# A change to a kernel

A Trainium2 kernel in raw Bass. Each change is traced through the code before it is run; then its result is given, and at the end why.

## The inputs

From the reference program:

~~~python
D_MODEL = 1024
BATCH = 1
SEQ = 512
DEPTH = 2
N_A_LAYERS = DEPTH // 2
N_B_LAYERS = DEPTH - N_A_LAYERS
CONV_WIDTH = 3
N_HEADS = 16
HEAD_DIM = D_MODEL // N_HEADS
N_KV_HEADS = 4
GQA_GROUP = N_HEADS // N_KV_HEADS
CMP_BLOCK = 32
CMP_STRIDE = 16
CMP_HIDDEN = 4 * HEAD_DIM
SEL_BLOCK = 64
SEL_TOP = 16
WINDOW = 512
Q_BLOCK = 128
N_EXPERTS = 16
N_GROUPS = 4
EXPERTS_PER_GROUP = N_EXPERTS // N_GROUPS
TOP_K = 2
D_FF_EXPERT = D_MODEL // 2
ALPHA = (2 * DEPTH) ** 0.25
BETA = (8 * DEPTH) ** -0.25
LN_EPS = 1e-5
NEG = -1e30
FORCE = 1e9
kernel_name = "hybrid_shortconv_nsa_yoco_moe"
_drawn_inputs = setup_inputs
def setup_inputs(seed: int = 0) -> dict:
    key = jax.random.key(seed)
    ks = jax.random.split(key, 24)
    f32 = jnp.float32
    D = D_MODEL
    nrm = lambda k, shape, s: jax.random.normal(k, shape, f32) * s
    gate_pattern = jnp.repeat(jnp.array([0.0, 0.0, 1.0, 0.0, 0.0, 1.0], f32), D)
    return {
        "x": nrm(ks[0], (BATCH, SEQ, D), 1.0),
        "c": nrm(ks[1], (BATCH, D), 1.0),
        "ada_w": nrm(ks[2], (DEPTH, D, 6 * D), 0.1 * D ** -0.5),
        "ada_b": gate_pattern[None, :] + nrm(ks[3], (DEPTH, 6 * D), 0.02),
        "ln_g": 1.0 + nrm(ks[4], (DEPTH, 2, D), 0.02),
        "ln_b": nrm(ks[5], (DEPTH, 2, D), 0.02),
        "conv_w_in": nrm(ks[6], (N_A_LAYERS, D, 3 * D), D ** -0.5),
        "conv_w": nrm(ks[7], (N_A_LAYERS, CONV_WIDTH, D), CONV_WIDTH ** -0.5),
        "conv_b": nrm(ks[8], (N_A_LAYERS, D), 0.02),
        "conv_w_out": nrm(ks[9], (N_A_LAYERS, D, D), BETA * D ** -0.5),
        "w_kv": nrm(ks[10], (D, 6 * N_KV_HEADS * HEAD_DIM), D ** -0.5),
        "cmp_pe": nrm(ks[11], (2, CMP_BLOCK, HEAD_DIM), 0.02),
        "cmp_w1": nrm(ks[12], (2, CMP_BLOCK * HEAD_DIM, CMP_HIDDEN), (CMP_BLOCK * HEAD_DIM) ** -0.5),
        "cmp_b1": nrm(ks[13], (2, CMP_HIDDEN), 0.02),
        "cmp_w2": nrm(ks[14], (2, CMP_HIDDEN, HEAD_DIM), CMP_HIDDEN ** -0.5),
        "cmp_b2": nrm(ks[15], (2, HEAD_DIM), 0.02),
        "w_qg": nrm(ks[16], (N_B_LAYERS, D, N_HEADS * HEAD_DIM + 3 * N_HEADS), D ** -0.5),
        "b_g": nrm(ks[17], (N_B_LAYERS, 3 * N_HEADS), 0.02),
        "w_o": nrm(ks[18], (N_B_LAYERS, N_HEADS * HEAD_DIM, D), BETA * (N_HEADS * HEAD_DIM) ** -0.5),
        "router_w": nrm(ks[19], (D, N_EXPERTS), D ** -0.5),
        "router_bias": nrm(ks[20], (N_EXPERTS,), 0.01),
        "w_gu": nrm(ks[21], (DEPTH, N_EXPERTS, D, 2 * D_FF_EXPERT), D ** -0.5),
        "w_down": nrm(ks[22], (DEPTH, N_EXPERTS, D_FF_EXPERT, D), BETA * D_FF_EXPERT ** -0.5),
    }
def setup_inputs(seed=0):
    import zlib
    import numpy as np
    out = dict(_drawn_inputs(seed))
    spreads = {}
    factors = {'cmp_pe': 13.681, 'cmp_b1': 5.288, 'cmp_b2': 4.704, 'b_g': 26.675}
    for name, (base, spread) in spreads.items():
        noise = np.random.default_rng([zlib.crc32(name.encode()), seed]).standard_normal(out[name].shape)
        drawn = base * np.exp(spread * noise) if base else spread * noise
        out[name] = __import__('jax').numpy.asarray(drawn.astype(out[name].dtype))
    for name, factor in factors.items():
        out[name] = (out[name] * factor).astype(out[name].dtype)
    return out
~~~

## The kernel

This version passes the check below. Parts that the changes do not touch are left out, as marked.

~~~python
from contextlib import ExitStack
import concourse.bass as bass
from concourse import mybir
F32 = mybir.dt.float32
F32R = mybir.dt.float32r
BF16 = mybir.dt.bfloat16
U32 = mybir.dt.uint32
ALU = mybir.AluOpType
ACT = mybir.ActivationFunctionType
AX_X = mybir.AxisListType.X
P = 128
BANK = 512
D = 1024
SEQ = 512
DEPTH = 2
KD = D // P
TT = SEQ // P
# ... lines 18 to 20 left out
NE, NG, EPG, FF = 16, 4, 4, 512
# ... lines 22 to 33 left out
def hybrid_trunk(nc, x, c, ada_w, ada_b, ln_g, ln_b, conv_w_in, conv_w, conv_b, conv_w_out,
# ... lines 35 to 57 left out
    with ExitStack() as ctx:
# ... lines 59 to 63 left out
        def at(name, shape, dt, offset):
            return nc.alloc_sbuf_tensor_at(name, shape, dt, offset=offset)
# ... lines 66 to 72 left out
        class Count:
            pool = {}
            def __init__(self, name, total=0):
                if name not in Count.pool:
                    Count.pool[name] = [sem(name), 0]
                self.sem, self.base = Count.pool[name]
                Count.pool[name][1] += total
            def at(self, value):
                return self.sem, self.base + value
# ... lines 82 to 85 left out
        KB = 1024
        X0 = region(16416)
        U0 = region(32 * KB)
        V0 = region(32 * KB)
        S0 = region(40 * KB + 128)
        A0 = region(12 * KB)
        rows = at("rows", [P, 3, D], F32, A0)
        ident = new("ident", [P, P], F32)
        identb = new("identb", [P, P], BF16)
        ones_col = new("ones_col", [P, 1], F32)
# ... lines 96 to 109 left out
        bcol = new("bcol", [P, KD], F32)
        rbias = new("rbias", [P, NE], F32)
        xt = at("xt", [P, TT, D], F32, X0)
        z = at("z", [P, 4, SEQ + 2], F32, X0)
# ... lines 114 to 119 stand in the diff
        acc = at("acc", [P, 2, D], F32, S0 + 16 * KB)
        bias0 = at("bias0", [P, D], F32, S0 + 24 * KB)
        modrow = at("modrow", [P, D], F32, S0 + 28 * KB)
        ada2 = at("ada2", [P, NADA, D], F32, w_lo_at)
        acc2 = at("acc2", [P, 4, D], F32, X0)
        us = at("us", [P, 2, D], F32, S0 + 32 * KB)
        arow = at("arow", [P, D], F32, S0)
        brow = at("brow", [P, D], F32, S0 + 4 * KB)
        mod_r = at("mod_r", [4 * KD, P], F32, S0 + 21 * KB)
        ytmp = at("ytmp", [P, 2, BANK], F32, S0 + 17 * KB)
        small_rows = at("small_rows", [P, P], F32, U0)
        bank = [ctx.enter_context(nc.psum_tensor(f"bank{i}", [P, BANK], F32)) for i in range(8)]
# ... lines 132 to 141 left out
        dve_step = sem("dve_step")
# ... lines 143 to 156 left out
        def row(key):
            return rows[:, row_slot(key), :]
# ... lines 159 to 163 left out
        def load_block(sp, b, src):
            if b >= NRAW:
                sp.wait_ge(blk_used, b - NRAW + 1)
            sp.dma_start(shape_block(raw[:, b % NRAW, :], src), src).then_inc(raw_in[b % NRAW], 16)
        def split_hi(act, b):
# ... lines 169 to 171 left out
            nc.scalar.activation(w_hi[:, b % NSPLIT, :], raw[:, b % NRAW, :], ACT.Copy).then_inc(hi_done, 1)
        def split_lo(dve, b):
            dve.wait_ge(hi_done, b + 1)
            s = b % NRAW
            nc.vector.tensor_tensor(w_lo[:, s, :], raw[:, s, :], w_hi[:, b % NSPLIT, :].bitcast(F32),
                                    ALU.subtract).then_inc(lo_done, 1)
        def mm3(o, lh, ll, rh, rl, start, stop):
            nc.tensor.matmul(o, lh, rl, start=start, stop=False)
            nc.tensor.matmul(o, ll, rh, start=False, stop=False)
            return nc.tensor.matmul(o, lh, rh, start=False, stop=stop)
        def link(eng, count, step, ins):
            ins.then_inc(step, 1)
            count[0] += 1
            eng.wait_ge(step, count[0])
        dve_n = [0]
        def small_loads(eng):
            eng.wait_ge(small_clear, 1)
            half_swap = cmp_pe.rearrange("i (a h) d -> (i a) h d", h=2)
            for dst, src in (
# ... lines 191 to 198 left out
                eng.dma_start(dst, src).then_inc(small_in, 16)
        N_SMALL = 8
        def constants(pool):
            nc.gpsimd.memset(ident[:], 0.0).then_inc(const_step, 1)
# ... lines 203 to 209 left out
            nc.gpsimd.tensor_copy(identb[:], ident[:]).then_inc(const_step, 1)
# ... lines 211 to 220 left out
        class AdaPass:
            def __init__(self, j0, j1, ring, accs, bias, row_, n_ring, n_acc):
                self.j0, self.j1, self.ring, self.accs, self.bias, self.row = j0, j1, ring, accs, bias, row_
                self.n_ring, self.n_acc = n_ring, n_acc
                n = j1 - j0
                self.loaded = [Count(f"ada{j0}_in{i}", 16 * n * KD // n_ring) for i in range(n_ring)]
                self.cleared = Count("ada_cleared", n if bias is None else 1)
                self.bias_in, self.mac = Count(f"ada{j0}_bias_in", 16 * n), Count("ada_mac", n * KD)
                self.summed, self.row_made, self.stored = (Count("mod_sum", n), Count("mod_row", 2 * n),
                                                           Count("mod_stored", 16 * n))
# ... lines 231 to 255 left out
        def row_load(pool, key):
            kind, l, v = key
            if kind == "mod":
                j = mod_order.index((l, v))
                mod_stored(pool, j)
                src = scratch["mods"][j, :]
            else:
                src = (ln_g if kind == "g" else ln_b)[l, v]
            if row_count(key):
                pool.wait_ge(row_used[row_slot(key)], row_count(key))
            pool.dma_start(row(key), src.partition_broadcast(P)).then_inc(row_in[row_slot(key)], 16)
# ... lines 267 to 270 left out
        def ada_macs(dve, s, t0, n):
            for t in range(t0, min(t0 + n, (s.j1 - s.j0) * KD)):
# ... lines 273 to 283 left out
                nc.vector.scalar_tensor_tensor(out=a, in0=s.ring[:, t % s.n_ring, :], scalar=silu_c[:, k:k + 1],
                                               in1=a if k or s.bias is None else s.bias[:], op0=ALU.mult,
                                               op1=ALU.add).then_inc(s.mac.sem, 1)
        def mod_sums(pe, s, j, banks):
# ... lines 288 to 291 left out
            for h in range(2):
                m = nc.tensor.matmul(banks[h][0:1, :], ones_col[:, 0:1],
                                     s.accs[:, n % s.n_acc, h * BANK:(h + 1) * BANK], start=True, stop=True)
            m.then_inc(s.summed.sem, 1)
        def mod_rows(act, s, j, banks):
            n = j - s.j0
            act.wait_ge(*s.summed.at(n + 1))
            if n >= 1:
                act.wait_ge(*s.stored.at(16 * n))
            dst = s.row[0:1, n % s.n_acc, :] if s.bias is None else s.row[0:1, :]
            for h in range(2):
                nc.scalar.activation(dst[:, h * BANK:(h + 1) * BANK], banks[h][0:1, :],
                                     ACT.Copy).then_inc(s.row_made.sem, 1)
        class Turn:
            def __init__(self, ready=None, banks=(4, 5, 6, 7)):
                self.banks = banks
                self.ready = ready or Count("turn_ready", TT)
                self.turned = Count("turn_turned", 2 * TT)
                self.hi, self.lo = Count("turn_hi", 2 * TT), Count("turn_lo", 2 * TT)
        def turn_pe(pe, s, src, i):
            pe.wait_ge(*s.ready.at(i + 1))
            for h in range(2):
                n = 2 * i + h
                if n >= 4:
                    pe.wait_ge(*s.lo.at(n - 3))
                for q in range(4):
                    t = nc.tensor.transpose(bank[s.banks[n % 4]][:, q * P:(q + 1) * P],
                                            src[:, (4 * h + q) * P:(4 * h + q + 1) * P], ident[:])
                t.then_inc(s.turned.sem, 1)
        def turn_act(act, s, dst_hi, i):
            for h in range(2):
                n = 2 * i + h
                act.wait_ge(*s.turned.at(n + 1))
# ... lines 325 to 330 stand in the diff
                dve.wait_ge(*s.hi.at(n + 1))
                part = (slice(None), slice(4 * h, 4 * h + 4), slice(i * P, (i + 1) * P))
                nc.vector.tensor_tensor(dst_lo[part], bank[s.banks[n % 4]][:].rearrange("p (k t) -> p k t", k=4),
                                        dst_hi[part].bitcast(F32), ALU.subtract).then_inc(s.lo.sem, 1)
        def modulate(dve, s, l, sc, sh, i):
# ... lines 336 to 338 left out
            if i >= 2:
                dve.wait_ge(*s.turned.at(2 * (i - 1)))
# ... lines 341 to 344 left out
            m = nc.vector.tensor_tensor(u, u, row(("mod", l, sh)), ALU.add).then_inc(s.ready.sem, 1)
            if i == TT - 1:
                dve.wait_ge(*s.ready.at(TT))
                row_free(dve, ("mod", l, sc), ("mod", l, sh))
        class Norm:
            def __init__(self, l, w):
                self.l, self.w, self.gate = l, w, ("mod", l, (G1, G2)[w])
                (self.stat, self.root, self.coef, self.norm, self.gain, self.done) = (
                    Count("ln_" + n, TT) for n in ("stat", "root", "coef", "norm", "gain", "done"))
        def norm_stats(dve, s, i):
            for h in range(2):
                b = nc.vector.bn_stats(ln_stat[:, i, 6 * h:6 * h + 6], xt[:, i, h * BANK:(h + 1) * BANK])
                b.then_inc(dve_step, 1)
                dve_n[0] += 1
            dve.wait_ge(dve_step, dve_n[0])
# ... lines 360 to 370 left out
        def norm_apply(act, s, i):
            act.wait_ge(*s.coef.at(i + 1))
            nc.scalar.activation(xt[:, i, :], xt[:, i, :], ACT.Identity, bias=ln_mv[:, i, 4:5],
                                 scale=ln_mv[:, i, 3:4]).then_inc(s.norm.sem, 1)
        def norm_gain(dve, s, i):
            if i == 0:
                wait_row(dve, ("g", s.l, s.w))
            dve.wait_ge(*s.norm.at(i + 1))
            nc.vector.tensor_tensor(xt[:, i, :], xt[:, i, :], row(("g", s.l, s.w)), ALU.mult).then_inc(s.gain.sem, 1)
            if i == TT - 1:
                dve.wait_ge(*s.gain.at(TT))
# ... lines 382 to 389 left out
        def norm_shift(pool, s, i):
            if i == 0:
                wait_row(pool, ("b", s.l, s.w))
            pool.wait_ge(*s.gain.at(i + 1))
            nc.gpsimd.tensor_tensor(xt[:, i, :], xt[:, i, :], row(("b", s.l, s.w)), ALU.add).then_inc(s.done.sem, 1)
            if i == TT - 1:
                pool.wait_ge(*s.done.at(TT))
                row_free(pool, ("b", s.l, s.w))
        norms = {(l, w): Norm(l, w) for l in range(DEPTH) for w in range(2)}
        turn_u, turn_moe0, turn_x, turn_q, turn_moe1 = (
            Turn(), Turn(norms[0, 0].norm, (0, 1, 2, 3)), Turn(norms[0, 1].done), Turn(),
            Turn(norms[1, 0].norm, (0, 1, 2, 7)))
        class Proj:
            def __init__(self, tag, b0, banks):
                self.banks = banks
                self.b0, self.mm, self.res = b0, Count("proj_mm", 2 * (TT - 1)), Count("proj_gated", 2 * TT)
        def proj_pe(pe, s, b0, free):
            for n in range(2):
                for kh in range(2):
# ... lines 409 to 416 left out
                    for i in range(TT):
                        if n == 1 and kh == 0 and i == TT - 1:
                            pe.wait_ge(*moes[0].pre.at(1))
# ... lines 420 to 427 left out
        def proj_residual(dve, s, ln, n, i):
# ... lines 429 to 439 left out
            nc.vector.scalar_tensor_tensor(out=xt[:, i, h], in0=xt[:, i, h], scalar=ALPHA, in1=y,
                                           op0=ALU.mult, op1=ALU.add).then_inc(s.res.sem, 1)
        conv_c, conv_z, conv_t, conv_v, conv_hi, conv_lo = (sem("conv_" + n) for n in ("c", "z", "t", "v", "hi", "lo"))
# ... lines 443 to 477 left out
        def conv_act(act):
            for b in range(N_CIN):
                g, kh = b // 2, b % 2
                half, part = g // 3, g % 3
                if kh == 1:
                    if part == 0:
                        for m in range(4):
# ... lines 485 to 487 left out
                            else:
                                act.wait_ge(*turn_u.turned.at(2 * TT))
                            nc.scalar.activation(ct[:, m, :], bank[m][:], ACT.Copy).then_inc(conv_c, 1)
# ... lines 491 to 497 left out
                    if part == 2:
                        for m in range(4):
                            q = 4 * half + m
                            act.wait_ge(conv_v, q + 1)
                            nc.scalar.activation(v_hi[:, q, :], ct[:, m, :], ACT.Copy).then_inc(conv_hi, 1)
# ... lines 503 to 508 left out
        def conv_dve(dve):
            for b in range(N_CIN):
# ... lines 511 to 526 left out
                if kh == 1 and part == 1:
                    for tap in (1, 0):
                        for m in range(4):
# ... lines 530 to 532 left out
                            t = nc.vector.scalar_tensor_tensor(
                                out=ct[:, m, :], in0=z[:, m, tap:tap + SEQ],
                                scalar=small[:, C_CW + 8 * tap + q:C_CW + 8 * tap + q + 1], in1=ct[:, m, :],
                                op0=ALU.mult, op1=ALU.add)
                            t.then_inc(dve_step, 1)
                            dve_n[0] += 1
                        dve.wait_ge(dve_step, dve_n[0])
                if kh == 1 and part == 2:
                    for m in range(4):
                        q = 4 * half + m
                        dve.wait_ge(conv_hi, q + 1)
                        nc.vector.tensor_tensor(v_lo[:, q, :], ct[:, m, :], v_hi[:, q, :].bitcast(F32),
                                                ALU.subtract).then_inc(conv_lo, 1)
# ... lines 546 to 560 stand in the diff
            split_lo(dve, b0 + NSPLIT)
            dve.wait_ge(*s.logit.at(1))
            nc.vector.tensor_copy(mod_cols[:].rearrange("p i k -> p (i k)"), bank[s.proj_banks[7]][:, 0:4 * KD]
                                  ).then_inc(s.pre.sem, 1)
            dve.wait_ge(*s.pre.at(1))
            dve.wait_ge(*s.pre_in.at(16 * 7))
            sc, sh, g, b = (mod_cols[:, i, :] for i in range(4))
            link(dve, dve_n, dve_step, nc.vector.scalar_tensor_tensor(out=acol[:], in0=sc, scalar=1.0, in1=g,
                                                                      op0=ALU.add, op1=ALU.mult))
            link(dve, dve_n, dve_step, nc.vector.scalar_tensor_tensor(out=bcol[:], in0=sc, scalar=1.0, in1=b,
# ... lines 571 to 576 stand in the diff
            nc.vector.scalar_tensor_tensor(out=arow[:], in0=row(("mod", l, SC2)), scalar=1.0, in1=row(("g", l, 0)),
                                           op0=ALU.add, op1=ALU.mult).then_inc(s.pre.sem, 1)
            link(dve, dve_n, dve_step, nc.vector.scalar_tensor_tensor(
                out=us[:, 0, :], in0=row(("mod", l, SC2)), scalar=1.0, in1=row(("b", l, 0)), op0=ALU.add, op1=ALU.mult))
            dve.wait_ge(*s.pre.at(4))
            row_free(dve, ("mod", l, SC2))
            nc.vector.tensor_tensor(brow[:], us[:, 0, :], brow[:], ALU.add).then_inc(s.pre.sem, 1)
            dve.wait_ge(x_back, 16 * TT * times)
# ... lines 585 to 592 stand in the diff
                if i >= 1:
                    norm_coef(dve, ln, i - 1)
                dve.wait_ge(*proj.res.at(TT + i + 1))
# ... lines 596 to 606 stand in the diff
            for v in (SC2, SH2):
                mod_stored(pool, mod_order.index((l, v)))
            row_load(pool, ("mod", l, SC2))
            row_load(pool, ("g", l, 0))
# ... lines 611 to 613 left out
            for i, src in enumerate((scratch["mods"][mod_order.index((l, SC2)), :],
                                     scratch["mods"][mod_order.index((l, SH2)), :], ln_g[l, 0], ln_b[l, 0])):
                pool.dma_start(mod_r[KD * i:KD * (i + 1), :], src.rearrange("(k p) -> k p", p=P)).then_inc(s.pre_in.sem, 16)
            pool.dma_start(rw[:], router_w.rearrange("(k p) n -> p k n", p=P)).then_inc(s.pre_in.sem, 16)
            pool.dma_start(rbias[:], router_bias.partition_broadcast(P)).then_inc(s.pre_in.sem, 16)
            row_load(pool, ("mod", l, G1))
            for i in range(TT):
                u = us[:, i % 2, :]
                pool.wait_ge(*s.ln0.norm.at(i + 1))
                pool.wait_ge(*s.pre.at(5))
                if i >= 2:
                    pool.wait_ge(*s.u_out[i % 2].at(16))
# ... lines 626 to 639 stand in the diff
        sg = at("sg", [P, FF], F32, V0 + 8 * KB)
        hh = at("hh", [P, FF], F32, V0 + 10 * KB)
        ye = at("ye", [P, 2, D], F32, V0 + 12 * KB)
        xe_hi = at("xe_hi", [P, 2, KD, P], F32R, S0)
        xe_lo = at("xe_lo", [P, 2, KD, P], F32R, S0 + 8 * KB)
        ht_hi = at("ht_hi", [P, 4, P], F32R, S0 + 16 * KB)
        ht_lo = at("ht_lo", [P, 4, P], F32R, S0 + 18 * KB)
        yg = at("yg", [P, 2 * TT, D], F32, U0)
        rat = [R0]
        def rnew(name, shape, dt=F32):
            n = 1
            for s in shape[1:]:
                n *= s
            here = rat[0]
            rat[0] += (n * (2 if dt == BF16 else 4) + 31) // 32 * 32
            assert rat[0] <= S0 + 30 * KB
# ... lines 656 to 663 stand in the diff
        oh1 = rnew("oh1", [P, TT, NE])
        oh2 = rnew("oh2", [P, TT, NE])
        pos = rnew("pos", [P, TT, NE])
        pairs = rnew("pairs", [P, TT * NG, 6])
# ... lines 668 to 678 left out
        longest_u = rnew("longest_u", [P, 1], U32)
        class Moe:
            def __init__(self, l):
                self.l, self.b0, self.ln, self.ln0 = l, B_MOE[l], norms[l, 1], norms[l, 0]
# ... lines 683 to 692 stand in the diff
                    "oh_made", "tok_mm", "tok_made", "xg_turned", "xe_hi_made", "xe_lo_made", "sg_made", "h_made",
                    "h_turned", "ht_hi_made", "ht_lo_made", "y_made")}
                (self.oh_made, self.tok_mm, self.tok_made, self.xg_turned, self.xe_hi_made, self.xe_lo_made,
                 self.sg_made, self.h_made, self.h_turned, self.ht_hi_made, self.ht_lo_made, self.y_made) = each.values()
                self.y_w1, self.res = Count("moe_y_w1", TT), Count("moe_res", TT)
                self.turn = (turn_moe0, turn_moe1)[l]
                self.u_out = [Count(f"moe_u_out{i}", 32) for i in range(2)]
                self.xg_in = [Count(f"moe_xg_in{i}", 8 * NE) for i in range(2)]
                self.y_out = [Count(f"moe_y_out{i}", 8 * NE) for i in range(2)]
                self.yg_in = [Count(f"moe_yg_in{i}", 32) for i in range(TT)]
        moes = [Moe(l) for l in range(DEPTH)]
        def bc(ap, shape, axis):
# ... lines 705 to 720 stand in the diff
            pe.wait_ge(*s.pre_in.at(16 * 7))
            nc.tensor.transpose(bank[s.proj_banks[7]][:, 0:4 * KD], mod_r[:], ident[0:4 * KD, 0:4 * KD]
# ... lines 723 to 733 stand in the diff
            V = nc.vector
            full, grp = [P, TT, NE], [P, TT, NG]
            dve.wait_ge(*s.logit.at(2))
            lg = bank[s.proj_banks[4]][:, 0:TT * NE].rearrange("p (i e) -> p i e", e=NE)
            go(V.tensor_reduce(col[:, 0, :], lg, AX_X, ALU.max))
            V.tensor_tensor(aff[:], lg, bc(col[:, 0, :], full, 2), ALU.subtract).then_inc(s.exp_in.sem, 1)
            dve.wait_ge(*s.expd.at(1))
            go(V.tensor_reduce(col[:, 1, :], aff[:], AX_X, ALU.add))
            go(V.reciprocal(col[:, 1, :], col[:, 1, :]))
            go(V.tensor_tensor(aff[:], aff[:], bc(col[:, 1, :], full, 2), ALU.mult))
            go(V.tensor_tensor(bia[:], aff[:], bc(rbias[:], full, 1), ALU.add))
# ... lines 745 to 763 left out
            V.tensor_tensor(chosen[:], oh1[:], oh2[:], ALU.add).then_inc(s.chose.sem, 1)
# ... lines 765 to 771 left out
            dve.wait_ge(*s.posd.at(1))
            go(V.tensor_copy(pos[:], bank[5][:, 0:TT * NE].rearrange("p (i e) -> p i e", e=NE)))
            go(V.tensor_scalar(tmp[:], chosen[:], -4096.0, 4096.0, ALU.mult, ALU.add))
            V.tensor_tensor(posm[:, 0:NE, :].rearrange("p e i -> p i e"), tmp[:], pos[:], ALU.add).then_inc(s.listed.sem, 1)
        def places_dve(dve, s):
            def go(ins):
                link(dve, dve_n, dve_step, ins)
# ... lines 779 to 787 left out
            V.tensor_reduce(longest[:], bank[5][:, TT * NE:(TT + 1) * NE], AX_X, ALU.max).then_inc(s.listed.sem, 1)
# ... lines 789 to 791 left out
            def go(ins):
                link(dve, dve_n, dve_step, ins)
# ... lines 794 to 800 left out
        def places_pe(pe, s):
            pe.wait_ge(*s.chose.at(1))
# ... lines 803 to 807 left out
            m.then_inc(s.posd.sem, 1)
        def after(eng, semaphore, value):
            if not isinstance(value, int) or value > 0:
                if isinstance(semaphore, Count):
                    semaphore, value = semaphore.at(value)
                eng.wait_ge(semaphore, value)
        def one_hot(dve, s, pair, p):
            after(dve, s.tok_mm, 2 * pair + p - 1)
            shape = [P, TT, P]
            nc.vector.tensor_tensor(oneh[:, p, :, :], bc(slots[:], shape, 1),
                                    bc(posm[:, 2 * pair + p, :], shape, 2), ALU.is_equal).then_inc(s.oh_made.sem, 1)
# ... lines 819 to 825 left out
        def list_dve(dve, s, pair, p):
            dve.wait_ge(*s.tok_mm.at(2 * pair + p + 1))
            after(dve, s.xg_in[p], 16 * pair)
            nc.vector.tensor_scalar(tok[:, p, :], bank[7][:, 0:1], bank[7][:, 1:2], None, ALU.add).then_inc(s.tok_made.sem, 1)
# ... lines 830 to 852 left out
        def rows_dve(dve, s, pair, p):
            dve.wait_ge(*s.xe_hi_made.at(2 * pair + p + 1))
            for h in range(2):
                m = nc.vector.tensor_tensor(xe_lo[:, p, 4 * h:4 * h + 4, :],
                                            bank[6 + h][:].rearrange("p (k t) -> p k t", k=4),
                                            xe_hi[:, p, 4 * h:4 * h + 4, :].bitcast(F32), ALU.subtract)
            m.then_inc(s.xe_lo_made.sem, 1)
# ... lines 860 to 878 left out
        def step_hi(act, s, pair, p, i):
            b, slot, used, hslot = step_block(s, pair, p, i)
            if not isinstance(b, int) or b < B_END:
                act.wait_ge(raw_in[slot], 16 * used + 16)
                act.wait_ge(blk_used, b - NSPLIT + 1)
                nc.scalar.activation(w_hi[:, hslot, :], raw[:, slot, :], ACT.Copy).then_inc(hi_done, 1)
        def step_lo(dve, s, pair, p, i):
            b, slot, _, hslot = step_block(s, pair, p, i)
            if not isinstance(b, int) or b < B_END:
                dve.wait_ge(hi_done, b + 1)
                nc.vector.tensor_tensor(w_lo[:, slot, :], raw[:, slot, :], w_hi[:, hslot, :].bitcast(F32),
                                        ALU.subtract).then_inc(lo_done, 1)
# ... lines 891 to 955 left out
        def expert_dve(dve, s, pair, p, last=False):
# ... lines 957 to 968 left out
            nc.vector.tensor_tensor(ht_lo[:], bank[6][:].rearrange("p (k t) -> p k t", k=4),
                                    ht_hi[:].bitcast(F32), ALU.subtract).then_inc(s.ht_lo_made.sem, 1)
# ... lines 971 to 992 left out
        over_w = at("over_w", [P, KD, D], F32, V0)
        over_wd = at("over_wd", [P, 4, D], F32, S0)
        over_ht = at("over_ht", [P, 4, P], F32, S0 + 16 * KB)
# ... lines 996 to 1002 stand in the diff
            def __init__(self, l):
                (self.weights_in, self.gate_up, self.silu, self.h, self.turned, self.ht, self.down,
                 self.added, self.step) = (
                    sem(f"over{l}_" + n) for n in ("weights_in", "gate_up", "silu", "h", "turned", "ht",
                                                   "down", "added", "step"))
        overs = [Over(l) for l in range(DEPTH)]
        def if_over(eng, s):
            eng.wait_ge(*s.listed.at(3))
            return eng.If(eng.value_load(longest_u[0:1, 0:1], min_val=0, max_val=SEQ) > LIMIT)
# ... lines 1012 to 1024 left out
        def over_pe(pe, s):
            o = overs[s.l]
            with if_over(pe, s):
                pe.wait_ge(*s.y_made.at(NE))
                with pe.Fori(0, NE) as e:
                    pe.wait_ge(o.weights_in, 32 * e + 32)
                    for i in range(TT):
# ... lines 1032 to 1042 left out
                        m.then_inc(o.turned, 1)
# ... lines 1044 to 1050 left out
        def over_act(act, s):
            o = overs[s.l]
            with if_over(act, s):
                with act.Fori(0, NE) as e:
                    for i in range(TT):
                        act.wait_ge(o.gate_up, TT * e + i + 1)
                        nc.scalar.activation(over_sg[:], bank[0][:], ACT.Silu).then_inc(o.silu, 1)
                        act.wait_ge(o.turned, TT * e + i + 1)
                        nc.scalar.activation(over_ht[:], bank[6][:].rearrange("p (k t) -> p k t", k=4), ACT.Copy
                                             ).then_inc(o.ht, 1)
        def over_dve(dve, s):
            o, n = overs[s.l], [0]
            def go(ins):
                link(dve, n, o.step, ins)
# ... lines 1065 to 1071 stand in the diff
                over_k_view = over_k[:].rearrange("p e i -> p i e")
                go(V.tensor_tensor(over_k_view, oh1[:], bc(prow[:, 0, :], [P, TT, NE], 2), ALU.mult))
                go(V.tensor_tensor(over_tmp[:], oh2[:], bc(prow[:, 1, :], [P, TT, NE], 2), ALU.mult))
                go(V.tensor_tensor(over_k_view, over_k_view, over_tmp[:], ALU.add))
# ... lines 1076 to 1089 left out
                dve.wait_ge(*s.ln0.done.at(TT))
# ... lines 1091 to 1095 left out
        def moe_sp(sp, s, next_blocks):
# ... lines 1097 to 1102 left out
            for i in range(TT):
                sp.wait_ge(*s.u_made.at(2 * i + 2))
# ... lines 1105 to 1112 left out
            for b, src in next_blocks:
                load_block(sp, b, src)
            over_sp(sp, s)
        def moe_pool(pool, s):
            for p in range(2):
# ... lines 1118 to 1126 stand in the diff
                    row_load(pool, ("g", s.l, 1))
                    row_load(pool, ("b", s.l, 1))
            for p in range(2):
                pool.wait_ge(*s.y_out[p].at(16 * PAIRS))
# ... lines 1131 to 1141 left out
        def moe_act(act, s):
            act.wait_ge(*s.exp_in.at(1))
            nc.scalar.activation(aff[:], aff[:], ACT.Exp).then_inc(s.expd.sem, 1)
# ... lines 1145 to 1148 left out
            for i in range(TT):
                act.wait_ge(*s.yg_in[i].at(32))
                nc.scalar.activation(yg[:, 2 * i, :], yg[:, 2 * i, :], ACT.Copy, scale=wpass[:, 0, i:i + 1]
# ... lines 1152 to 1157 left out
        def moe_dve(dve, s):
            route_dve(dve, s)
            dve.wait_ge(*s.listed.at(1))
            one_hot(dve, s, 0, 0)
# ... lines 1162 to 1169 stand in the diff
            for i in range(TT + 1):
                if i >= 1:
                    norm_coef(dve, s.ln, i - 1)
                if i < TT:
                    if i == 0:
                        wait_row(dve, s.ln.gate)
                        dve.wait_ge(*s.ln0.done.at(TT))
                    dve.wait_ge(*s.y_w1.at(i + 1))
                    y = yg[:, 2 * i, :]
                    link(dve, dve_n, dve_step, nc.vector.scalar_tensor_tensor(
                        out=y, in0=yg[:, 2 * i + 1, :], scalar=wpass[:, 1, i:i + 1], in1=y, op0=ALU.mult, op1=ALU.add))
                    link(dve, dve_n, dve_step, nc.vector.tensor_tensor(y, y, row(s.ln.gate), ALU.mult))
                    nc.vector.scalar_tensor_tensor(out=xt[:, i, :], in0=xt[:, i, :], scalar=ALPHA, in1=y,
                                                   op0=ALU.mult, op1=ALU.add).then_inc(s.res.sem, 1)
# ... lines 1184 to 1187 left out
                if i >= 1:
                    norm_gain(dve, s.ln, i - 1)
        def moe_pe(pe, s, proj):
            front_pe(pe, s, proj)
# ... lines 1192 to 1198 stand in the diff
            all_experts(pe, expert_pe, s)
            over_pe(pe, s)
        SEL, WIN = 0, 1
        HC = 2
        NC4 = NKV * NCMP
        VW = HD
        vsw = at("vsw", [P, 2, TT, NKV, VW], F32, S0)
        S1 = S0 + (2 * TT * NKV * VW * 4 + 31) // 32 * 32
        kct = at("kct", [P, 4, SEQ], F32, S1)
# ... lines 1208 to 1258 left out
        def kv_pe(pe):
            for i in range(TT):
                turn_pe(pe, turn_x, xt[:, i, :], i)
            pe.wait_ge(*turn_x.lo.at(2 * TT))
# ... lines 1263 to 1297 left out
        def kv_act(act):
            for i in range(TT):
                turn_act(act, turn_x, u_hi, i)
            for g in range(3):
                split_hi(act, B_KV + 2 * g + NSPLIT)
                if g == 0:
                    for m in range(4):
# ... lines 1305 to 1308 left out
                        nc.scalar.activation(kct[:, m, :], bank[m][:], ACT.Copy).then_inc(kv_copy, 1)
                elif g == 1:
                    flat_act(act, 0)
                if g:
                    for m in range(2):
                        act.wait_ge(kv_mm, 3 + 5 * (g - 1) + m + 1)
                        src = bank[((4, 5), (2, 3))[g - 1][m]]
# ... lines 1316 to 1322 left out
        def kv_dve(dve):
            for i in range(TT):
                turn_dve(dve, turn_x, u_hi, u_lo, i)
            for g in range(3):
                split_lo(dve, B_KV + 2 * g + NSPLIT)
                if g:
                    for m in range(2):
                        src = bank[((4, 5), (2, 3))[g - 1][m]]
# ... lines 1331 to 1339 left out
                    for i in range(TT):
# ... lines 1341 to 1344 left out
                        src = bank[((6, 7, 0, 1), (4, 5, 6, 7))[g - 1][i]]
                        nc.vector.tensor_copy(vsw[:, g - 1, i, :, :],
                                              src[:, 0:2 * P].rearrange("p (h d) -> p h d", d=HD)).then_inc(kv_v, 1)
# ... lines 1348 to 1369 left out
        def flat_act(act, i):
# ... lines 1371 to 1373 left out
            nc.scalar.activation(fl_hi[:], fl[:], ACT.Copy).then_inc(fl_hi_made, 1)
        def flat_lo_dve(dve, i):
            dve.wait_ge(fl_hi_made, i + 1)
            nc.vector.tensor_tensor(fl_lo[:], fl[:], fl_hi[:].bitcast(F32), ALU.subtract).then_inc(fl_lo_made, 1)
# ... lines 1378 to 1426 left out
        def cmp_dve(dve):
# ... lines 1428 to 1438 left out
            for o in range(2):
                nc.vector.tensor_tensor(kc2_lo[o * HD:(o + 1) * HD, :, 0:NCMP],
                                        kcf[0:HD, :].rearrange("p (h n) -> p h n", n=NCMP),
                                        kc2_hi[0:HD, :, 0:NCMP].bitcast(F32), ALU.subtract).then_inc(kc_made, 1)
            dve.wait_ge(kc_mm, 2)
            nc.vector.tensor_tensor(vc[0:NCMP, :, :], bank[5][0:NCMP, 0:NKV * HD].rearrange("p (h d) -> p h d", d=HD),
                                    bc(vb2[0:NCMP, :], [NCMP, NKV, HD], 1), ALU.add).then_inc(kc_made, 1)
        SCALE = HD ** -0.5
        def q_pe(pe):
# ... lines 1448 to 1450 left out
            pe.wait_ge(*turn_q.lo.at(2 * TT))
# ... lines 1452 to 1489 left out
        def q_heads_dve(dve, g, c_):
            for h in range(2):
                dve.wait_ge(q_hi, 4 * g + 2 * c_ + h + 1)
                part, other = slice(h * HD, (h + 1) * HD), slice((1 - h) * HD, (2 - h) * HD)
                nc.vector.scalar_tensor_tensor(out=q2[other, g % 2, 2 * c_ + h, :], in0=q_bank(g, c_)[part, :],
                                               scalar=SCALE, in1=q2[part, g % 2, 2 * c_ + h, :].bitcast(F32),
                                               op0=ALU.mult, op1=ALU.subtract).then_inc(q_lo, 1)
        def q_act(act):
            act.wait_ge(wg_in, 16)
            nc.scalar.activation(wg_hi[:], wg[:], ACT.Copy).then_inc(wg_hi_made, 1)
# ... lines 1500 to 1502 left out
            nc.scalar.activation(gate_t[0:3 * NH, :], bank[6][0:3 * NH, :], ACT.Copy).then_inc(gate_copied, 1)
# ... lines 1504 to 1508 left out
        def q_dve(dve):
            for i in range(TT + 1):
# ... lines 1511 to 1514 left out
                if i == 1:
                    dve.wait_ge(wg_hi_made, 1)
                    nc.vector.tensor_tensor(wg_lo[:], wg[:], wg_hi[:].bitcast(F32), ALU.subtract).then_inc(wg_lo_made, 1)
            dve.wait_ge(gate_turned, 1)
            dve.wait_ge(att_in, 16 * 3)
            nc.vector.tensor_tensor(gates[:].rearrange("p i h j -> p i (h j)"),
                                    bank[7][:, 0:TT * 48].rearrange("p (i n) -> p i n", n=48),
                                    bc(bg[:], [P, TT, 48], 1), ALU.add).then_inc(gate_sum, 1)
            dve.wait_ge(x_saved, 16 * TT)
            dve.wait_ge(*turn_q.turned.at(2 * TT))
# ... lines 1525 to 1540 left out
        def unit(u):
            g, j = divmod(u, NUG)
            step = (j - 1) // 2
# ... lines 1544 to 1573 left out
        def turn_pe_unit(pe, u):
# ... lines 1575 to 1578 left out
            for k in range(TT):
                src = prob_c[:, k, :, :].rearrange("p h n -> p (h n)") if is_cmp(u) else prob[:, n % 3, k * P:(k + 1) * P]
# ... lines 1581 to 1602 left out
        def o_hi_act(act, pair):
            act.wait_ge(att_v, 5 * pair + 5)
            nc.scalar.activation(v_chunk(pair, 0), bank[5 + pair % 2][:], ACT.Copy).then_inc(att_oh, 1)
# ... lines 1606 to 1633 left out
        def out_tile_pe(pe, n, kh, i):
# ... lines 1635 to 1644 left out
            if n == 1 and kh == 0 and i == TT - 1:
                pe.wait_ge(*moes[1].pre.at(1))
# ... lines 1647 to 1703 left out
        def probs_act(act, u):
# ... lines 1705 to 1714 left out
            nc.scalar.activation(dst, bank[3 + u % 2][:], ACT.Copy).then_inc(att_tc, 1)
# ... lines 1716 to 1793 left out
        def attention_pool(pool):
            pool.wait_ge(*turn_q.ready.at(TT))
# ... lines 1796 to 1819 left out
        def att_pool(pool):
            pool.wait_ge(*norms[0, 1].done.at(TT))
# ... lines 1822 to 1843 left out
        def att_sp(sp):
            for b in range(3, 6):
                load_block(sp, B_KV + b, kv[b])
            for i in range(TT):
                sp.wait_ge(*norms[0, 1].done.at(i + 1))
                sp.dma_start(scratch["x"][i * P:(i + 1) * P, :], xt[:, i, :]).then_inc(x_saved, 16)
# ... lines 1850 to 1860 left out
            for i in range(TT):
                sp.dma_start(xt[:, i, :], scratch["x"][i * P:(i + 1) * P, :]).then_inc(x_back, 16)
        block = ctx.enter_context(nc.Block())
        @block.sync
        def _(sp):
            for i in range(TT):
                sp.dma_start(xt[:, i, :], x[0, i * P:(i + 1) * P, :]).then_inc(x_in, 16)
# ... lines 1868 to 1873 left out
            for i in range(TT):
                sp.dma_start(xt[:, i, :], x[0, i * P:(i + 1) * P, :]).then_inc(x_back, 16)
# ... lines 1876 to 1878 left out
            for i in range(TT):
                sp.wait_ge(*norms[1, 1].done.at(i + 1))
                sp.dma_start(out[0, i * P:(i + 1) * P, :], xt[:, i, :]).then_inc(stored, 16)
# ... lines 1882 to 1915 left out
        def _(dve):
            nc.vector.memset(small_rows[:], 0.0).then_inc(small_clear, 1)
            nc.vector.memset(bias0[:], 0.0).then_inc(ada_a.cleared.sem, 1)
            nc.vector.memset(ones_col[:], 1.0).then_inc(const_v, 1)
# ... lines 1920 to 1932 left out
            dve.wait_ge(*turn_u.turned.at(2 * TT))
# ... lines 1934 to 1941 left out
        def _(pe):
            pe.wait_ge(const_step, N_CONST)
            pe.wait_ge(small_in, 16 * N_SMALL)
            nc.tensor.transpose(bank[0][:, 0:P], small_rows[:], ident[:]).then_inc(small_t, 1)
# ... lines 1946 to 1952 left out
            pe.wait_ge(*turn_u.lo.at(2 * TT))
# ... lines 1954 to 1959 left out
def kernel(**inputs):
# ... lines 1961 to 1970 left out
    scratch = {name: nc.dram_tensor(f"scratch_{name}", shape, F32, kind="Internal").ap() for name, shape in
# ... lines 1972 to 1976 left out
~~~

## The check

Each version is built for the chip and then run in the instruction-level simulator with its race detector on. The run must end, and the outputs must be finite and agree with the reference within bounds. A version can fail by a data race, a semaphore race, a deadlock, NaN or inf, wrong values, a read of memory that it has not written, or a refusal by the build. The simulator fills memory that was never written with NaN and refuses most reads of bytes that still belong to an earlier tile. The race detector takes semaphore waits and drains, with what follows from them, as order. Queue order serves between TensorE's matmuls and transposes, except in the row-tile case below; on another engine it does not order a compute instruction's write after an earlier compute instruction's read, whatever the distance. It also counts as data races, when nothing orders them, two engines on one PSUM bank and 32-partition quadrant, reads included; two matmuls from different row tiles of one tiling mode into one bank and quadrant; and two Pool instructions in which different Q7 cores both read or both write the same 16 partitions, the cores being counted from each operand's start partition. A wait on an engine's compute instruction covers its earlier compute instructions. Most reads of SBUF or PSUM bytes last written under another tensor's name are refused, padding included.

## Change 1, to the kernel above

~~~diff
--- before.py
+++ after.py
@@ -114,6 +114,7 @@
         ct = at("ct", [P, 4, SEQ], F32, X0 + 4 * (SEQ + 2) * 4)
         u_hi = at("u_hi", [P, KD, SEQ], F32R, U0)
         u_lo = at("u_lo", [P, KD, SEQ], F32R, U0 + 16 * KB)
+        u_t = at("u_t", [P, KD, SEQ], F32, U0 + 16 * KB)
         v_hi = at("v_hi", [P, KD, SEQ], F32R, V0)
         v_lo = at("v_lo", [P, KD, SEQ], F32R, V0 + 16 * KB)
         ada = at("ada", [P, NADA, D], F32, S0)
@@ -325,6 +326,16 @@
                 nc.scalar.activation(dst_hi[:, 4 * h:4 * h + 4, i * P:(i + 1) * P],
                                      bank[s.banks[n % 4]][:].rearrange("p (k t) -> p k t", k=4),
                                      ACT.Copy).then_inc(s.hi.sem, 1)
+        def turn_pe_plain(pe, s, src, i):
+            pe.wait_ge(*s.ready.at(i + 1))
+            for h in range(2):
+                n = 2 * i + h
+                if n >= 4:
+                    pe.wait_ge(*s.hi.at(n - 3))
+                for q in range(4):
+                    t = nc.tensor.transpose(bank[s.banks[n % 4]][:, q * P:(q + 1) * P],
+                                            src[:, (4 * h + q) * P:(4 * h + q + 1) * P], ident[:])
+                t.then_inc(s.turned.sem, 1)
         def turn_dve(dve, s, dst_hi, dst_lo, i):
             for h in range(2):
                 n = 2 * i + h
@@ -546,15 +557,13 @@
         def front_act(act, s, b0):
             for b in range(b0, b0 + 2):
                 split_hi(act, b + NSPLIT)
-            act.wait_ge(*s.pre.at(3))
-            nc.scalar.activation(rw_hi[:], rws[:], ACT.Copy).then_inc(s.rw_hi_made.sem, 1)
             split_hi(act, b0 + 2 + NSPLIT)
             for i in range(TT):
                 norm_root(act, s.ln0, i)
                 norm_apply(act, s.ln0, i)
                 if i >= 1:
-                    turn_act(act, s.turn, u_hi, i - 1)
-            turn_act(act, s.turn, u_hi, TT - 1)
+                    turn_act(act, s.turn, u_t, i - 1)
+            turn_act(act, s.turn, u_t, TT - 1)
             split_hi(act, b0 + 3 + NSPLIT)
         def front_dve(dve, s, proj, b0, times):
             l, ln = s.l, s.ln0
@@ -571,6 +580,10 @@
                                                                       op0=ALU.add, op1=ALU.mult))
             nc.vector.tensor_tensor(bcol[:], bcol[:], sh, ALU.add).then_inc(s.pre.sem, 1)
             nc.vector.tensor_tensor(rws[:], rw[:], bc(acol[:], [P, KD, NE], 2), ALU.mult).then_inc(s.pre.sem, 1)
+            dve.wait_ge(*s.pre.at(2))
+            link(dve, dve_n, dve_step, nc.vector.tensor_tensor(rwb[:], rw[:], bc(bcol[:], [P, KD, NE], 2), ALU.mult))
+            nc.vector.tensor_reduce(rwb_sum[:], rwb[:].rearrange("p k e -> p e k"), AX_X, ALU.add
+                                    ).then_inc(s.rwb_made.sem, 1)
             wait_row(dve, ("mod", l, SC2))
             wait_row(dve, ("g", l, 0))
             wait_row(dve, ("b", l, 0))
@@ -585,8 +598,6 @@
             split_lo(dve, b0 + 1 + NSPLIT)
             for i in range(TT):
                 proj_residual(dve, proj, ln, 0, i)
-            dve.wait_ge(*s.rw_hi_made.at(1))
-            nc.vector.tensor_tensor(rw_lo[:], rws[:], rw_hi[:].bitcast(F32), ALU.subtract).then_inc(s.rw_lo_made.sem, 1)
             split_lo(dve, b0 + 2 + NSPLIT)
             for i in range(TT):
                 proj_residual(dve, proj, ln, 1, i)
@@ -596,11 +607,7 @@
                 norm_stats(dve, ln, i)
                 if i == TT - 1:
                     row_free(dve, ln.gate)
-                if i >= 2:
-                    turn_dve(dve, s.turn, u_hi, u_lo, i - 2)
             norm_coef(dve, ln, TT - 1)
-            turn_dve(dve, s.turn, u_hi, u_lo, TT - 2)
-            turn_dve(dve, s.turn, u_hi, u_lo, TT - 1)
             split_lo(dve, b0 + 3 + NSPLIT)
         def front_pool(pool, s):
             l = s.l
@@ -626,14 +633,11 @@
                 nc.gpsimd.tensor_tensor(u, xt[:, i, :], arow[:], ALU.mult).then_inc(s.u_made.sem, 1)
                 pool.wait_ge(*s.u_made.at(2 * i + 1))
                 nc.gpsimd.tensor_tensor(u, u, brow[:], ALU.add).then_inc(s.u_made.sem, 1)
-        def x_tile_pool(pool, s, i, step):
-            if step == 0:
-                pool.wait_ge(*s.turn.turned.at(2 * (i + 1)))
-                pool.wait_ge(*s.u_made.at(2 * i + 2))
-                nc.gpsimd.tensor_tensor(xt[:, i, :], xt[:, i, :], row(("g", s.l, 0)), ALU.mult).then_inc(s.ln0.gain.sem, 1)
-            else:
-                pool.wait_ge(*s.ln0.gain.at(i + 1))
-                nc.gpsimd.tensor_tensor(xt[:, i, :], xt[:, i, :], row(("b", s.l, 0)), ALU.add).then_inc(s.ln0.done.sem, 1)
+        def x_rows_dve(dve, s, i):
+            dve.wait_ge(*s.u_made.at(2 * i + 2))
+            nc.vector.tensor_tensor(xt[:, i, :], xt[:, i, :], row(("g", s.l, 0)), ALU.mult).then_inc(s.ln0.gain.sem, 1)
+            dve.wait_ge(*s.ln0.gain.at(i + 1))
+            nc.vector.tensor_tensor(xt[:, i, :], xt[:, i, :], row(("b", s.l, 0)), ALU.add).then_inc(s.ln0.done.sem, 1)
         PAIRS = NE // 2
         R0 = S0 + 24 * KB
         xg = at("xg", [P, 2, D], F32, V0)
@@ -656,8 +660,8 @@
             return at(name, shape, dt, here)
         rw = at("rw", [P, KD, NE], F32, S0 + 30 * KB)
         rws = at("rws", [P, KD, NE], F32, S0 + 30 * KB + 512)
-        rw_hi = at("rw_hi", [P, KD, NE], F32R, S0 + 30 * KB + 1024)
-        rw_lo = at("rw_lo", [P, KD, NE], F32R, S0 + 30 * KB + 1536)
+        rwb = at("rwb", [P, KD, NE], F32, S0 + 30 * KB + 1024)
+        rwb_sum = at("rwb_sum", [P, NE], F32, S0 + 30 * KB + 1536)
         aff = rnew("aff", [P, TT, NE])
         bia = rnew("bia", [P, TT, NE])
         tmp = rnew("tmp", [P, TT, NE])
@@ -683,10 +687,8 @@
                 self.proj_banks = ((0, 1, 2, 3, 4, 5, 6, 7), (0, 1, 2, 7, 3, 4, 5, 6))[l]
                 self.pre_in, self.pre, self.u_made = Count("moe_pre_in", 16 * 7), Count("moe_pre", 5), Count("moe_u_made", 2 * TT)
                 self.u, self.y = scratch[f"u{l}"], scratch[f"y{l}"]
-                once = {n: Count("moe_" + n, 1) for n in ("rw_hi_made", "rw_lo_made", "exp_in",
-                                                           "expd", "chose", "posd")}
-                (self.rw_hi_made, self.rw_lo_made, self.exp_in, self.expd, self.chose,
-                 self.posd) = once.values()
+                once = {n: Count("moe_" + n, 1) for n in ("rwb_made", "exp_in", "expd", "chose", "posd")}
+                self.rwb_made, self.exp_in, self.expd, self.chose, self.posd = once.values()
                 self.listed, self.logit = Count("moe_listed", 3), Count("moe_logit", 2)
                 self.over_done = Count("moe_over_done", 1)
                 each = {n: Count("moe_" + n, NE) for n in (
@@ -705,16 +707,16 @@
             return ap.unsqueeze(axis).to_broadcast(shape)
         def router_pe(pe, s, proj, i):
             if i == 0:
-                pe.wait_ge(*s.rw_lo_made.at(1))
-                pe.wait_ge(*s.pre.at(2))
+                pe.wait_ge(*s.pre.at(3))
+                pe.wait_ge(*s.rwb_made.at(1))
                 pe.wait_ge(*proj.res.at(TT + 1))
             o = bank[s.proj_banks[4]][:, i * NE:(i + 1) * NE]
             t = slice(i * P, (i + 1) * P)
+            nc.tensor.matmul(o, ones_col[:, 0:1].to_broadcast([P, P]), rwb_sum[:], start=True, stop=False)
             for k in range(KD):
-                nc.tensor.matmul(o, bcol[:, k:k + 1].to_broadcast([P, P]), rw[:, k, :], start=(k == 0), stop=False)
-            pe.wait_ge(*s.turn.lo.at(2 * (i + 1)))
-            for k in range(KD):
-                m = mm3(o, u_hi[:, k, t], u_lo[:, k, t], rw_hi[:, k, :], rw_lo[:, k, :], start=False, stop=(k == KD - 1))
+                if k % 4 == 0:
+                    pe.wait_ge(*s.turn.hi.at(2 * i + k // 4 + 1))
+                m = nc.tensor.matmul(o, u_t[:, k, t], rws[:, k, :], start=False, stop=(k == KD - 1))
             if i == TT - 1:
                 m.then_inc(s.logit.sem, 1)
         def cols_pe(pe, s):
@@ -723,11 +725,11 @@
                                 ).then_inc(s.logit.sem, 1)
         def front_pe(pe, s, proj):
             pe.wait_ge(*proj.res.at(TT))
-            turn_pe(pe, s.turn, xt[:, 0, :], 0)
+            turn_pe_plain(pe, s.turn, xt[:, 0, :], 0)
+            router_pe(pe, s, proj, 0)
             for i in range(1, TT):
-                turn_pe(pe, s.turn, xt[:, i, :], i)
-                router_pe(pe, s, proj, i - 1)
-            router_pe(pe, s, proj, TT - 1)
+                turn_pe_plain(pe, s.turn, xt[:, i, :], i)
+                router_pe(pe, s, proj, i)
         def route_dve(dve, s):
             def go(ins):
                 link(dve, dve_n, dve_step, ins)
@@ -996,7 +998,7 @@
         over_sg = at("over_sg", [P, FF], F32, S0 + 18 * KB)
         over_h = at("over_h", [P, FF], F32, S0 + 20 * KB)
         over_y = at("over_y", [P, TT, D], F32, U0)
-        over_u = at("over_u", [P, KD, SEQ], F32, U0 + 16 * KB)
+        over_u = u_t
         over_k = at("over_k", [P, NE, TT], F32, S0 + 22 * KB)
         over_tmp = at("over_tmp", [P, TT, NE], F32, S0 + 22 * KB + 512)
         class Over:
@@ -1065,7 +1067,6 @@
             V = nc.vector
             with if_over(dve, s):
                 dve.wait_ge(blk_used, s.b0 + EBLK * NE)
-                go(V.tensor_tensor(over_u[:], u_hi[:].bitcast(F32), u_lo[:].bitcast(F32), ALU.add))
                 go(V.tensor_tensor(over_u[:], over_u[:], bc(acol[:], [P, KD, SEQ], 2), ALU.mult))
                 go(V.tensor_tensor(over_u[:], over_u[:], bc(bcol[:], [P, KD, SEQ], 2), ALU.add))
                 go(V.tensor_tensor(prow[:], wk[:], wpass[:], ALU.subtract))
@@ -1118,9 +1119,7 @@
                 pool.wait_ge(*s.u_out[p].at(32))
             for e in range(NE):
                 gather(pool, s, e // 2, e % 2)
-                if 1 <= e <= 2 * TT:
-                    x_tile_pool(pool, s, (e - 1) // 2, (e - 1) % 2)
-                if e == 2 * TT:
+                if e == 2:
                     row_load(pool, ("mod", s.l, G2))
                     pool.wait_ge(*s.ln0.done.at(TT))
                     row_free(pool, ("g", s.l, 0), ("b", s.l, 0))
@@ -1162,8 +1161,12 @@
             one_hot(dve, s, 0, 1)
             list_dve(dve, s, 0, 0)
             list_dve(dve, s, 0, 1)
+            x_rows_dve(dve, s, 0)
+            x_rows_dve(dve, s, 1)
+            rows_dve(dve, s, 0, 0)
+            x_rows_dve(dve, s, 2)
+            x_rows_dve(dve, s, 3)
             places_dve(dve, s)
-            rows_dve(dve, s, 0, 0)
             begin_dve(dve, s)
             all_experts(dve, expert_dve, s)
             over_dve(dve, s)
@@ -1192,7 +1195,7 @@
             places_pe(pe, s)
             list_pe(pe, s, 0, 0)
             list_pe(pe, s, 0, 1)
-            pe.wait_ge(*s.turn.lo.at(2 * TT))
+            pe.wait_ge(*s.turn.hi.at(2 * TT))
             pe.wait_ge(*s.tok_made.at(2))
             rows_pe(pe, s, 0, 0)
             begin_pe(pe, s)
~~~

### Trace

1. The hunks, in order.
- New name `u_t`, F32 [P,8,512], at U0+16 KB, the bytes of `u_lo`.
- New `turn_pe_plain`: like `turn_pe`, but a bank is freed by `s.hi`, not `s.lo`.
- `front_act`: no `rw_hi` copy, and `turn_act` writes `u_t`.
- `front_dve`: adds `rwb`, `rwb_sum` and `rwb_made`; drops `rw_lo` and all three `turn_dve` calls.
- `x_tile_pool` (Pool) becomes `x_rows_dve` (DVE) on `xt`, counts gain and done.
- `rw_hi`, `rw_lo` become `rwb` (512 B) and `rwb_sum` (64 B).
- `Moe` counts: `rw_hi_made` and `rw_lo_made` out, `rwb_made` in.
- `router_pe`: one ones-matmul plus 8 fp32 matmuls per tile, waiting on `turn.hi`.
- `front_pe`: `router_pe(i)` directly after turn i.
- `over_u = u_t`; the sum of `u_hi` and `u_lo` goes.
- `moe_pool`: no tile work, and the G2 load moves to e == 2.
- `moe_dve`: `x_rows_dve` calls added, `places_dve` after `rows_dve`.
- `moe_pe`: waits `turn.hi.at(8)` instead of `turn.lo.at(8)`.

2. `u_t`. Is its first read preceded by a write under that name? `turn_act(act, s.turn, u_t, i)` writes [:, 4h:4h+4, 128i:128i+128]. The router waits `turn.hi.at(2 * i + k // 4 + 1)`: i=0, k=0 needs 1; k=4 needs 2; i=3, k=4 needs 8. Each half is written before it is read. The old PE readers of `u_lo` in these bytes precede the transposes on PE, and ACT waits for `turned`, which covers them. `over_u` is the same tensor, so its name agrees with the writer. This place closes.

3. `turn_pe_plain`. n=0..3 have no bank wait beyond `proj.res.at(TT)`. n=4 waits hi ≥ 1, n=7 waits hi ≥ 4. With no DVE reader left for these banks, ACT is the only reader, and hi covers it.

4. Can `router_pe(0)` before turn 1 make a cycle? It waits hi 1 and 2, from `turn_act(0)`, which stands after `norm_apply(1)` on ACT. That waits for coef 2 from DVE, whose residual inputs are projection matmuls issued before `front_pe`. Nothing there needs turn 1, so no cycle forms here.

5. Router arithmetic. `rwb = rw * bcol` is summed over k into `rwb_sum`; the ones stationary sums it over 128 partitions into every token row. Then normalized x, transposed, times `rws = rw * acol`. This equals the old sum. DVE waits `pre.at(2)` (the `bcol` write) before `rwb`; the link orders `rwb` before the reduce; PE waits `pre.at(3)` for `rws` and `rwb_made.at(1)`. Operands are fp32 in SBUF on both sides. `start=True` clears the bits of the bank, but the groups for i=0..3 run one after another, so no open partial sum is lost. By the Trainium skill's page on PSUM only bits are cleared and not data, so finished columns stay.

6. SBUF placement. `rwb` occupies S0+30 KB+1024 to +1536 and `rwb_sum` +1536 to +1600; `us` begins at S0+32 KB. No overlap with `us`.

7. `x_rows_dve`. It overwrites `xt[:, i]`, read by PE transposes and Pool's `us` product. DVE has waited for `s.logit.at(2)` in `route_dve`, on a PE instruction after all transposes, and waits `u_made.at(2i+2)`. The add waits gain i+1. `front_dve` has waited for both rows. Gain and done still receive TT increments each. Pool at e == 2 waits for done 4; DVE reaches it after `rows_dve(0,0)`, which needs gather 0 only, already issued on Pool. The inner waits of `gather` are left out, but its printed dependency `tok_made` for e=0 and 1 is made before this.

8. Counts taken from a shared pool. `Count.__init__` sets `self.base` to the running total of that name, then adds `total`. Every counter must therefore really receive its declared increments before the next user of the name. `rw_hi_made` and `rw_lo_made` are gone together with their increments; `rwb_made` has total 1 and one increment per layer. `turn_hi` gets 8 per Turn from `turn_act`, as declared. What of `turn_lo`?

9. `self.hi, self.lo = Count("turn_hi", 2 * TT), Count("turn_lo", 2 * TT)` stands in `Turn`, with no hunk touching it. Construction order is `turn_u, turn_moe0, turn_x, turn_q, turn_moe1`, so the bases of `turn_lo` are 0, 8, 16, 24, 32. The increments come from `turn_dve`: `.then_inc(s.lo.sem, 1)`.

10. Values by hand. Before the convolution `turn_u` brings the semaphore to 8; `pe.wait_ge(*turn_u.lo.at(2 * TT))` needs 8 and passes. During MoE 0 all `turn_dve(dve, s.turn, ...)` calls are deleted, so `turn_moe0` adds 0 instead of 8. The semaphore stands at 8 when `kv_pe` begins.

11. `kv_pe` calls `turn_pe(pe, turn_x, xt[:, i, :], i)`, still the old routine. i=0: n=0 and 1, no bank wait. i=1: n=2 and 3, none. i=2: n=4, `pe.wait_ge(*s.lo.at(n - 3))` waits `turn_lo` ≥ 16+1 = 17. DVE, in `kv_dve`, runs `turn_dve` for n=0..3 after hi, bringing `turn_lo` to 12. For n=4 it waits `turn_x.hi` 5, which needs ACT, which needs `turned` 5, which PE produces only after the wait for 17.

12. Can another printed increment supply the missing 5? The only increment of `turn_lo` shown is in `turn_dve`, and the later users (`turn_q`, `turn_moe1`) depend on this point. Even without the bank waits, `pe.wait_ge(*turn_x.lo.at(2 * TT))` would need 24 with at most 16 reached. PE, ACT and DVE stand still on every schedule.

13. Remaining places. In MoE 0 itself, `moe_pe` now waits `turn.hi.at(8)`, which is met, and no printed wait on `turn_moe0.lo` remains. `places_dve` after `rows_dve` reads bank 5, while `rows_pe` uses banks 6 and 7, so the printed lines show no conflict. Layer 0 thus runs through the MoE.

14. Weighing. Data flow, arithmetic and ordering of the new router hold in the printed lines. The certain fault is that `turn_moe0` still reserves 8 counts of `turn_lo` that nobody increments, so PE waits for 17 with the semaphore stuck at 12 at the third tile of `turn_x`. The forecast is a hang in the key/value front after MoE 0.

Verdict before the run: it deadlocks (chance of passing: 3 in 100).

### Result

The version deadlocked.

~~~text
DeadlockException: Deadlock detected!
simulate(): machine quiescent with 37 timeline(s) still parked — deadlock:
  core 0 I-1116: parked on SemWait { wait: SyncWait { sync_type: semaphore, id: 108, ant_name: Some("blk_used"), wait_mode: sem_ge_imm, wait_value: Some(118), wait_reg: None }, receive_overhead_ns: 8 }
  core 0 I-2108: parked on SemWait { wait: SyncWait { sync_type: semaphore, id: 149, ant_name: Some("turn_turned"), wait_mode: sem_ge_imm, wait_value: Some(21), wait_reg: None }, receive_overhead_ns: 8 }
  core 0 I-4226: parked on SemWait { wait: SyncWait { sync_type: semaphore, id: 150, ant_name: Some("turn_hi"), wait_mode: sem_ge_imm, wait_value: Some(21), wait_reg: None }, receive_overhead_ns: 7 }
[cut]
~~~

## Trying a fix

Steps 8 to 12 found this. The cut message omits PE's wait for `turn_lo` 17. `turn_turned` 21 is ACT's fifth half of `turn_x` (16 + 5), `turn_hi` 21 DVE's. Both MoE turns, the only ones whose `banks` begin at 0, must reserve zero; kv's bank waits must stay.

~~~diff
--- before.py
+++ after.py
@@ -309,5 +309,5 @@
                 self.ready = ready or Count("turn_ready", TT)
                 self.turned = Count("turn_turned", 2 * TT)
-                self.hi, self.lo = Count("turn_hi", 2 * TT), Count("turn_lo", 2 * TT)
+                self.hi, self.lo = Count("turn_hi", 2 * TT), Count("turn_lo", 0 if banks[0] == 0 else 2 * TT)
         def turn_pe(pe, s, src, i):
             pe.wait_ge(*s.ready.at(i + 1))
~~~

The `turn_lo` bases become 0, 8, 8, 16 and 24. PE's first bank wait in `turn_x` then needs 9, which `turn_dve` supplies, and the final wait needs 16. No printed wait uses a MoE turn's `lo`. The remaining risk is a second fault that the hang hid: layer 1 lets ACT write `u_t` over bytes that DVE filled before, after attention code that is largely left out. The printed waits make a pass more likely than not. Chance of passing: 77 in 100.

The patched version passed the check.

The pass confirms the count fault and that no later fault stood behind it in the check; the patched version was not run on a chip. The patch cures the fault: only the reserved `turn_lo` totals of the two MoE turns change, the bases of `turn_x`, `turn_q` and `turn_moe1` fall by 8 with them, and no wait is dropped or added. It gives up nothing of the change, but it ties the reservation to `banks[0] == 0`, so a later change of a turn's banks could bring the slip back. The printed code shows no other place to mend.

## Why change 1 failed

The rule comes from `Count.__init__`: every later user of a name counts its waits from the totals reserved before it, so each reserved total must be incremented in full for those waits to be met. Before the change, `turn_dve` ran for every tile of each MoE turn and delivered what `Turn` reserved. A chip would be harmed too: the Trainium skill's page on debugging hangs lists an unsatisfiable semaphore wait as a cause of hangs.

The trace in hindsight. The forecast was right. Steps 8 to 11 decided it, and they hold. Step 10 takes `turn_u`'s 8 increments from its final wait, since the calling lines are left out. Step 12 assumes that later users depend on this point, and step 7 leaves the inside of `gather` open. The patched version keeps the new router, `u_t` and `x_rows_dve`, so the simulator accepts those orders. That settles the doubts of steps 2 to 7 and 13 for the check, not for the chip.

To carry over. When a change deletes the increments of one user of a pooled cumulative semaphore, check that its reserved total goes too, and recompute the base and the waits of every later user of that name, even in code the change leaves alone.
